# A change to a kernel

A Trainium2 kernel in raw Bass. Each change is traced through the code before it is run; then its result is given, and at the end why.

## The inputs

From the reference program:

~~~python
D_MODEL = 1024
BATCH = 1
SEQ = 256
DEPTH = 1
HEAD_DIM = 64
A_HEADS = 8
B_HEADS = 8
N_SELF_HEADS = A_HEADS + B_HEADS
W_A = A_HEADS * HEAD_DIM
W_B = B_HEADS * HEAD_DIM
MOBA_BLOCK = 256
MOBA_TOPK = 3
MOBA_Q_CHUNK = 64
Q_BLOCK = 128
DSA_KV_RANK = 256
IDX_HEADS = 8
IDX_DIM = 32
DSA_TOPK = 256
REL_BUCKETS = 32
REL_MAX_DIST = 128
X_HEADS = 4
W_X = X_HEADS * HEAD_DIM
MEM_LEN = 256
N_GROUPS = 4
EXPERTS_PER_GROUP = 8
N_EXPERTS = N_GROUPS * EXPERTS_PER_GROUP
EXPERT_TOPK = 2
D_EXPERT = 512
MOE_BLOCK = 256
EPS = 1e-6
NEG = -1e30
OFF_AQ = 0
OFF_AK = OFF_AQ + W_A
OFF_AV = OFF_AK + W_A
OFF_BQ = OFF_AV + W_A
OFF_CKV = OFF_BQ + W_B
OFF_IQ = OFF_CKV + DSA_KV_RANK
OFF_IK = OFF_IQ + IDX_HEADS * IDX_DIM
OFF_IW = OFF_IK + IDX_DIM
OFF_GA = OFF_IW + IDX_HEADS
OFF_GB = OFF_GA + D_MODEL
IN_COLS = OFF_GB + D_MODEL
kernel_name = 'hybrid_moba_dsa_hmoe_block'
_drawn_inputs = setup_inputs
def setup_inputs(seed: int = 0) -> dict:
    key = jax.random.key(seed)
    ks = jax.random.split(key, 26)
    def nrm(k, shape, scale):
        return jax.random.normal(k, shape, jnp.float32) * scale
    def gain(k, shape):
        return 1.0 + 0.02 * jax.random.normal(k, shape, jnp.float32)
    L = DEPTH
    return {
        'x': nrm(ks[0], (BATCH, SEQ, D_MODEL), 1.0),
        'mem': nrm(ks[1], (BATCH, MEM_LEN, D_MODEL), 1.0),
        'rel_bias': nrm(ks[2], (REL_BUCKETS, N_SELF_HEADS), 0.5),
        'final_norm': gain(ks[3], (D_MODEL,)),
        'norm_mix': gain(ks[4], (L, D_MODEL)),
        'w_in': nrm(ks[5], (L, D_MODEL, IN_COLS), D_MODEL ** -0.5),
        'ckv_norm': gain(ks[6], (L, DSA_KV_RANK)),
        'w_uk': nrm(ks[7], (L, DSA_KV_RANK, W_B), DSA_KV_RANK ** -0.5),
        'w_uv': nrm(ks[8], (L, DSA_KV_RANK, W_B), DSA_KV_RANK ** -0.5),
        'w_oa': nrm(ks[9], (L, W_A, D_MODEL), W_A ** -0.5),
        'w_ob': nrm(ks[10], (L, W_B, D_MODEL), W_B ** -0.5),
        'w_out': nrm(ks[11], (L, D_MODEL, D_MODEL), D_MODEL ** -0.5),
        'norm_x': gain(ks[12], (L, D_MODEL)),
        'mem_norm': gain(ks[13], (L, D_MODEL)),
        'wq_x': nrm(ks[14], (L, D_MODEL, W_X), D_MODEL ** -0.5),
        'wk_x': nrm(ks[15], (L, D_MODEL, W_X), D_MODEL ** -0.5),
        'wv_x': nrm(ks[16], (L, D_MODEL, W_X), D_MODEL ** -0.5),
        'wo_x': nrm(ks[17], (L, W_X, D_MODEL), W_X ** -0.5),
        'norm_moe': gain(ks[18], (L, D_MODEL)),
        'w_group': nrm(ks[19], (L, D_MODEL, N_GROUPS), D_MODEL ** -0.5),
        'b_group': nrm(ks[20], (L, N_GROUPS), 0.01),
        'w_router': nrm(ks[21], (L, D_MODEL, N_EXPERTS), D_MODEL ** -0.5),
        'b_router': nrm(ks[22], (L, N_EXPERTS), 0.01),
        'w1': nrm(ks[23], (L, N_EXPERTS, D_MODEL, D_EXPERT), D_MODEL ** -0.5),
        'w3': nrm(ks[24], (L, N_EXPERTS, D_MODEL, D_EXPERT), D_MODEL ** -0.5),
        'w2': nrm(ks[25], (L, N_EXPERTS, D_EXPERT, D_MODEL), D_EXPERT ** -0.5),
    }
def setup_inputs(seed=0):
    import zlib
    import numpy as np
    out = dict(_drawn_inputs(seed))
    spreads = {}
    factors = {'final_norm': 9.034,
     'ckv_norm': 4.828,
     'norm_x': 4.887,
     'mem_norm': 4.769,
     'b_group': 33.496,
     'b_router': 43.473,
     'norm_moe': 8.0}
    for name, (base, spread) in spreads.items():
        noise = np.random.default_rng([zlib.crc32(name.encode()), seed]).standard_normal(out[name].shape)
        drawn = base * np.exp(spread * noise) if base else spread * noise
        out[name] = jnp.asarray(drawn.astype(out[name].dtype))
    for name, factor in factors.items():
        out[name] = (out[name] * factor).astype(out[name].dtype)
    return out
~~~

## The kernel

This version passes the check below. Parts that the changes do not touch are left out, as marked.

~~~python
import math
from contextlib import ExitStack
import numpy as np
import concourse.bass as bass
from concourse import mybir
ALU = mybir.AluOpType
ACT = mybir.ActivationFunctionType
AX_X = mybir.AxisListType.X
F32 = mybir.dt.float32
F32R = mybir.dt.float32r
I32 = mybir.dt.int32
BF16 = mybir.dt.bfloat16
# ... lines 13 to 23 left out
W_X = X_HEADS * HD
GROUPS, PER_GROUP = 4, 8
EXPERTS = GROUPS * PER_GROUP
D_E = 512
FC = D_E // P
N_RT = GROUPS + EXPERTS
RT_ROWS = 64
EPS = 1e-6
NEG = -1e30
TAKEN = -3e38
SCALE = HD ** -0.5
C_AQ, C_AK, C_AV, C_BQ = (i * W_HEADS for i in range(4))
C_CKV = 4 * W_HEADS
C_IQ = C_CKV + RANK
C_IK = C_IQ + IDX_HEADS * IDX_DIM
C_GA = C_IK + IDX_DIM + IDX_HEADS
C_GB = C_GA + D
SLOTS = 32
SHARE = P // SLOTS
STEPS = EXPERTS // SHARE
ROUNDS = T // SLOTS
RING = 3
MOE_SLOTS = [7, 1, 2, 0, 8, 3, 9, 4, 5, 6, 10]
MOE_RING = len(MOE_SLOTS)
EXTRA_UNIT = 3
# ... lines 49 to 54 stand in the diff
MOE_CHUNKS = 12
FIRST_GATHERS = [(6, (0,)), (7, (1,)), (2, (2, 3)), (3, (4, 5)), (6, (6, 7))]
UNROLL = 2
TURNS = STEPS // UNROLL
TURN_CHUNKS = UNROLL * MOE_CHUNKS
ALL_UNITS = STEPS * MOE_CHUNKS
K_ID, K_CAUSAL, K_SLOT = 0, P, 4 * P
K_KEPT = K_SLOT + SLOTS
K_LT, K_ONE = K_KEPT, K_KEPT + P
K_N = K_ONE + P
FAR = 1024
def shape_constants():
    c = np.zeros((P, K_N), np.float32)
    p = np.arange(P)[:, None]
    i = np.arange(P)[None, :]
    c[:, K_ID:K_ID + P] = p == i
    c[:, K_LT:K_LT + P] = np.where(p == i, -FAR, p < i)
    c[:, K_ONE:K_ONE + P] = 1.0
    c[:, K_CAUSAL:K_CAUSAL + P] = np.where(i > p, NEG, 0.0)
    c[:, K_CAUSAL + P:K_CAUSAL + 3 * P] = np.where(np.arange(T)[None, :] > p + P, NEG, 0.0)
    c[:, K_SLOT:K_SLOT + SLOTS] = np.arange(SLOTS) - FAR
    dist = T - 1 - np.arange(T + P)
    exact = BUCKETS // 2
    b = np.zeros((BUCKETS, T + P), np.float32)
    for m, n in enumerate(dist):
        if n < 0:
            continue
        if n >= exact:
            n = min(exact + int(math.log(n / exact) / math.log(MAX_DIST / exact) * (BUCKETS - exact)), BUCKETS - 1)
        b[n, m] = 1.0
    below = np.broadcast_to(np.where(dist < 0, NEG, 0.0).astype(np.float32), (2 * HEADS, T + P))
    return c, b, np.ascontiguousarray(below)
JOBS = (["iq", "ikw", "ckv", "aq0", "aq1", "ckvT", "ak0", "ak1", "av0", "av1"]
        + [f"ga{i}" for i in range(4)]
        + ["bq0", "bq1", "kb0", "kb1", "vb0", "vb1", "gb0", "gb1", "oa0", "oa1", "gb2", "oa2", "gb3", "oa3"]
        + [f"ob{i}" for i in range(4)] + ["km"]
        + [f"out{i}" for i in range(4)] + ["qx0", "qx1", "vm", "ox0", "ox1"]
        + [f"xo{i}" for i in range(4)])
CHUNKS = ["ckv_iq", "aq", "ak", "av", "ga0", "ga1", "bq", "uk_uv", "gb0", "gb1",
          "oa", "ob", "kx_qx", "out0", "out1", "vx_ox"]
CHUNK_SLOT = [c % RING for c in range(len(CHUNKS) - 1)] + [6]
LAST_JOB = {"ckv_iq": "ckv", "aq": "aq1", "ak": "ak1", "av": "av1", "ga0": "ga1", "ga1": "ga3",
            "uk_uv": "vb1", "bq": "bq1", "gb0": "gb1", "gb1": "gb3", "oa": "oa3", "ob": "ob3", "out0": "out1",
            "out1": "out3", "kx_qx": "qx", "vx_ox": "xo3"}
PARTS = {"uk_uv": 2, "out0": 2, "out1": 2, "kx_qx": 2, "vx_ox": 2}
assert CHUNK_SLOT[-1] == MOE_SLOTS[-2]
SPLITS = (["iq", "ikw", "ckv", "aq0", "aq1", "ak0", "ak1", "av0", "av1"] + [f"ga{i}" for i in range(4)]
          + ["bq0", "bq1", "gb0", "gb1", "oa0", "oa1", "gb2", "oa2", "gb3", "oa3"]
          + [f"ob{i}" for i in range(4)] + ["km"] + [f"out{i}" for i in range(4)] + ["qx", "vm"])
assert SPLITS.index("qx") % 2 == EARLY_HALF[8] and SPLITS[-1] == "vm"
# ... lines 105 to 110 stand in the diff
    return by_pool, sum((n in POOL_LOW) == by_pool for n in SPLITS[:SPLITS.index(name) + 1])
def landed(name):
    c = CHUNKS.index(name)
    s = CHUNK_SLOT[c]
    return s, 16 * sum(PARTS.get(CHUNKS[i], 1) for i in range(c + 1) if CHUNK_SLOT[i] == s)
def front_parts(s):
    return sum(PARTS.get(name, 1) for name, slot in zip(CHUNKS, CHUNK_SLOT) if slot == s)
def ring_place(q):
    return q - 1 if q > EXTRA_UNIT else q
def unit_landed(q):
    i = ring_place(q)
    s = MOE_SLOTS[i % MOE_RING]
    return s, 16 * (front_parts(s) + i // MOE_RING + 1)
def again_landed(j):
    i = (ALL_UNITS - 1 - AGAIN_RING + j % AGAIN_RING) % MOE_RING
    s = MOE_SLOTS[i]
    first_time = len(range(i, ALL_UNITS - 1, MOE_RING))
    return s, 16 * (front_parts(s) + first_time + j // AGAIN_RING + 1)
def decoder_layer(nc, x, mem, rel_bias, final_norm, norm_mix, w_in, ckv_norm, w_uk, w_uv, w_oa, w_ob,
                  w_out, norm_x, mem_norm, wq_x, wk_x, wv_x, wo_x, norm_moe, w_group, b_group,
                  w_router, b_router, w1, w3, w2, consts, buckets, below, out):
    with ExitStack() as ctx:
        def sb(name, shape, dt=F32):
            return ctx.enter_context(nc.sbuf_tensor(name, shape, dt))
        def sem(name):
            return ctx.enter_context(nc.semaphore(name))
        with ExitStack() as early:
            assert CHUNK_SLOT[CHUNKS.index("uk_uv")] == 1
# ... lines 139 to 153 left out
        with ExitStack() as early:
            h_high, h_low = (early.enter_context(nc.sbuf_tensor(f"h_{p}", [P, KD, T], F32R)) for p in ("high", "low"))
        slot_last = sb("slot_last", [P, SLOT])
        with ExitStack() as early:
            mT_high, mT_low = (early.enter_context(nc.sbuf_tensor(f"mT_{p}", [P, KD, T], F32R)) for p in ("high", "low"))
# ... lines 159 to 262 left out
        slot_in = [sem(f"slot_in{i}") for i in range(MOE_RING)]
        extra_in = sem("extra_in")
        early_half_in = {q: sem(f"early_half_in{q}") for q in EARLY_HALF}
        early_pair_in = {q: sem(f"early_pair_in{q}") for q in EARLY_PAIR}
# ... lines 267 to 275 left out
        split_high = sem("split_high")
        low_set = (sem("low_set_v"), sem("low_set_p"))
# ... lines 278 to 290 left out
        resid_set = sem("resid_set")
        xs_done, xmax_set, xexp_set, xprob_set = (
            sem("xs_done"), sem("xmax_set"), sem("xexp_set"), sem("xprob_set"))
        xpT_done, xpT_copied_a, xpT_copied_v = sem("xpT_done"), sem("xpT_copied_a"), sem("xpT_copied_v")
        xresid_set = sem("xresid_set")
        router_set, xturned, xT_copied = sem("router_set"), sem("xturned"), sem("xT_copied")
        rows_done, rows_copied = sem("rows_done"), sem("rows_copied")
        logits_done, rank_done, count_done, count_read, qscale_set = (
            sem("logits_done"), sem("rank_done"), sem("count_done"), sem("count_read"), sem("qscale_set"))
        rexp_asked, rexp_set = sem("rexp_asked"), sem("rexp_set")
        routed, most_set = sem("routed"), sem("most_set")
        sel_set, xe_done, xe_copied, selwT_done, selwT_copied = (
            sem("sel_set"), sem("xe_done"), sem("xe_copied"), sem("selwT_done"), sem("selwT_copied"))
        silu_set, act_set, actT_done, actT_copied = (
            sem("silu_set"), sem("act_set"), sem("actT_done"), sem("actT_copied"))
        y_left_done, y_copied_a, y_copied_v, added = (
            sem("y_left_done"), sem("y_copied_a"), sem("y_copied_v"), sem("added"))
        summed, again_done, fsq, frstd_set, out_written = (
            sem("summed"), sem("again_done"), sem("fsq"), sem("frstd_set"), sem("out_written"))
        left_weighted, left_set = sem("left_weighted"), sem("left_set")
        var_left_set, last_half_in = sem("var_left_set"), sem("last_half_in")
        out_set = [sem(f"out_set{t}") for t in range(TT)]
        dve_step, pool_step = sem("dve_step"), sem("pool_step")
        sel_made, moved = sem("sel_made"), sem("moved")
        exact_in, exact_set = sem("exact_in"), sem("exact_set")
# ... lines 316 to 321 stand in the diff
            j = JOBS.index(name)
            return j % 2, j // 2 + 1
        def job_computed(eng, name):
            b, n = job(name)
            eng.wait_ge(proj_done[b], n)
            return ps[:, b, :]
        def job_evacuated(eng, name):
            b, n = job(name)
            eng.wait_ge(proj_free[b], n)
        def evacuates(ins, name):
            ins.then_inc(proj_free[job(name)[0]], 1)
        def chunk(name):
            return ring[CHUNK_SLOT[CHUNKS.index(name)]]
        def w512(name):
            return chunk(name).rearrange("p (k n) -> p k n", k=KD)
        def halves(name):
            return chunk(name).rearrange("p (a k n) -> p a k n", a=2, k=KD)
        def weights(name):
            if name in ("iq", "ckv"):
                return "ckv_iq", halves("ckv_iq")[:, ("iq", "ckv").index(name)]
            if name in ("km", "qx"):
                return "kx_qx", halves("kx_qx")[:, ("km", "qx").index(name)]
            if name == "vm":
                return "vx_ox", halves("vx_ox")[:, 0]
            stem, i = name[:-1], int(name[-1])
            if stem in ("oa", "ob"):
                return stem, chunk(stem).rearrange("p (k n) -> p k n", k=4)[:, :, 256 * i:256 * i + 256]
            if stem == "out":
                return f"out{i // 2}", halves(f"out{i // 2}")[:, i % 2]
            c = f"{stem}{i // 2}" if stem in ("ga", "gb") else stem
            return c, w512(c)[:, :, 256 * (i % 2):256 * (i % 2) + 256]
        def part(buf, name):
            k, n = (KD, IKW) if name == "ikw" else weights(name)[1].shape[1:]
            return buf[:, SPLITS.index(name) % 2, 0:k * n].rearrange("p (k n) -> p k n", k=k)
        def pieces(name, buf):
            dst = part(buf, name)
            if name != "ikw":
                return [(weights(name)[1], dst)]
            keys = w_ikw[:, :, 0:IDX_DIM].unsqueeze(2).to_broadcast([P, KD, 3, IDX_DIM])
            return [(keys, dst[:, :, 0:3 * IDX_DIM].rearrange("p k (j d) -> p k j d", j=3)),
                    (w_ikw[:, :, IDX_DIM:], dst[:, :, 3 * IDX_DIM:])]
        def chunk_landed(eng, name):
            s, v = landed(name)
            eng.wait_ge(slot_in[s], v)
        def weights_landed(eng, name):
            if name == "ikw":
                eng.wait_ge(ikw_in, 16)
            else:
# ... lines 370 to 375 stand in the diff
        def low_weights(eng, name):
            eng.wait_ge(split_high, SPLITS.index(name) + 1)
            for (src, low), (_, high) in zip(pieces(name, w_low), pieces(name, w_high)):
                m = eng.tensor_tensor(low, src, high.bitcast(F32), ALU.subtract)
            m.then_inc(low_set[low_parts(name)[0]], 1)
        w_in2, w_out2 = w_in[0], w_out[0]
        block = ctx.enter_context(nc.Block())
        @block.sync
        def _(sp):
            def cols(c0, n):
                return w_in2.rearrange("(k p) n -> p k n", p=P)[:, :, c0:c0 + n]
            def chunk_done(name):
                if name in SPLITS:
                    weights_split(sp, SPLITS[SPLITS.index(name) - 1])
                    weights_split(sp, name)
                else:
                    job_computed(sp, name)
            def fill(name, parts, at=0):
                c = CHUNKS.index(name)
                s = CHUNK_SLOT[c]
                if s < RING and c >= RING:
                    chunk_done(LAST_JOB[CHUNKS[c - RING]])
                for src in parts:
                    n = src.shape[1] * src.shape[2]
                    dst = chunk(name)[:, at:at + n].rearrange("p (k n) -> p k n", n=src.shape[2])
                    sp.dma_start(dst, src).then_inc(slot_in[s], 16)
# ... lines 402 to 413 left out
            sp.dma_start(halves("ckv_iq")[:, 1], cols(C_CKV, 256)).then_inc(slot_in[0], 16)
# ... lines 415 to 456 left out
            def load(q):
                step, j = q // MOE_CHUNKS, q % MOE_CHUNKS
                s = MOE_SLOTS[ring_place(q) % MOE_RING]
                if q == 0:
                    for i, signal in enumerate((first_unit_in, slot_in[s])):
                        load_slice(0, 0, i, SLICE // 2, ring[s][:, i * SLOT // 2:(i + 1) * SLOT // 2], signal)
                elif step == 0 and j < 8:
                    load_slice(j % 2, 0, j // 2, SLICE, ring[s], slot_in[s])
                elif step == STEPS - 1 and j in (8, 9):
                    e = step * SHARE + 2 * (j - 8)
                    sp.dma_start(ring[s].rearrange("p (e n) -> p e n", e=2),
                                 expert_weights[2][:, e:e + 2, 0:2 * SLICE]).then_inc(slot_in[s], 16)
                elif step == STEPS - 1 and j == 10:
                    load_slice(2, step * SHARE, 2, SLICE, ring[s], slot_in[s])
                elif step == STEPS - 1 and j == 11:
                    for c in range(2):
                        n = 3 * SLICE + 512 * c
                        sp.dma_start(ring[s].rearrange("p (e c n) -> p c e n", e=SHARE, c=2)[:, c],
                                     expert_weights[2][:, step * SHARE:(step + 1) * SHARE,
                                                       n:n + 512]).then_inc(last_half_in if c else slot_in[s], 16)
                else:
                    load_unit(j // SHARE, step * SHARE + j % SHARE, s, slot_in[s])
# ... lines 479 to 483 left out
            def load_pair(q, half, signal):
                matrix, i = q % 2, q // 2
                at = slice(half * SLOT // 2, (half + 1) * SLOT // 2)
                src = expert_weights[matrix][:, 2 * half:2 * half + 2, i * SLICE:(i + 1) * SLICE]
                sp.dma_start(ring[MOE_SLOTS[ring_place(q)]][:, at].rearrange("p (e n) -> p e n", e=2), src).then_inc(signal, 16)
            def load_early_pair(q):
                assert CHUNK_SLOT[CHUNKS.index(weights(EARLY_PAIR[q])[0])] == MOE_SLOTS[ring_place(q)]
                weights_split(sp, EARLY_PAIR[q])
                load_pair(q, 0, early_pair_in[q])
            out_columns = w_out2.rearrange("(k p) n -> p k n", p=P)
            sp.wait_ge(s_done, 4)
            sp.wait_ge(o_done, 4)
            load(0)
            fill("kx_qx", [w[0].rearrange("(k p) n -> p k n", k=KD) for w in (wk_x, wq_x)])
            sp.wait_ge(s_read, 8)
            fill("vx_ox", [wo_x[0].rearrange("(k p) n -> p k n", p=P)], at=2048)
            fill("out0", [out_columns[:, :, 0:256], out_columns[:, :, 256:512]])
            fill("out1", [out_columns[:, :, 512:768], out_columns[:, :, 768:1024]])
            load_early_pair(4)
            assert MOE_SLOTS[0] == 7
            for i in range(1, MOE_RING):
                s = MOE_SLOTS[i]
                if i == EXTRA_ASKED:
                    sp.wait_ge(s_done, 8)
                    sp.wait_ge(o_done, 8)
                    sp.wait_ge(merge_added, 4)
                    load_slice(EXTRA_UNIT % 2, 0, EXTRA_UNIT // 2, SLICE, slot_extra, extra_in)
                    load_early_pair(1)
                if s < RING or s == 6:
                    chunk_done(LAST_JOB[[c for c, slot in zip(CHUNKS, CHUNK_SLOT) if slot == s][-1]])
# ... lines 514 to 526 stand in the diff
                else:
                    load(q)
                if s == 1:
                    load_half(11, EARLY_HALF[11], early_half_in[11])
                    load_early_pair(2)
                elif s == 3:
                    weights_split(sp, "vm")
                    for early in (10, 8, 9):
                        load_half(early, EARLY_HALF[early], early_half_in[early])
            for q in range(MOE_RING + 1, ALL_UNITS):
                i = ring_place(q) - MOE_RING
                if i == 0:
                    sp.wait_ge(first_half_used, 1)
                    s = MOE_SLOTS[0]
                    sp.dma_start(ring[s][:, 0:SLOT // 2].unsqueeze(1),
                                 expert_weights[0][:, SHARE:SHARE + 1, 0:SLOT // 2]).then_inc(refill_in, 16)
                    sp.wait_ge(chunk_used, 1)
                    sp.dma_start(ring[s][:, SLOT // 2:].unsqueeze(1),
                                 expert_weights[0][:, SHARE:SHARE + 1, SLOT // 2:]).then_inc(slot_in[s], 16)
                    continue
                sp.wait_ge(chunk_used, (i if i < EXTRA_UNIT else i + 1) + 1)
                load(q)
            sp.dma_start(fgain, final_norm.rearrange("(a d) -> a d", a=1).to_broadcast([P, D])).then_inc(fgain_in, 16)
            def load_again(turn, expert):
                for j in range(TURN_CHUNKS):
# ... lines 552 to 555 left out
                    load_unit(j % MOE_CHUNKS // SHARE, e, s, slot_in[s])
# ... lines 557 to 573 left out
        def _(pe):
# ... lines 575 to 612 left out
                return m
            def rows(name, w, src, tiles, c0, n):
                o = begin(name)
                kk = w.shape[1]
                for i, t in enumerate(tiles):
                    for k in range(kk):
                        m = pe.matmul(o[:, i * n:(i + 1) * n], src[:, k, t * P:(t + 1) * P], w[:, k, c0:c0 + n],
                                      start=(k == 0), stop=(k == kk - 1))
                end(m, name)
                return m
            def split_columns(name, src, ready=None):
                o = begin(name)
                wh, wl = part(w_high, name), part(w_low, name)
                kk = wh.shape[1]
                for low in range(2):
                    if low:
                        weights_split(pe, name)
                    else:
                        pe.wait_ge(split_high, SPLITS.index(name) + 1)
                    for i in range(2):
                        c = slice(i * P, i * P + P)
                        for k in range(kk):
                            if ready and i + low == 0:
                                ready(k)
                            for x_ in (src[:1] if low else src):
# ... lines 638 to 643 stand in the diff
                wh, wl = part(w_high, name), part(w_low, name)
                for low in range(2):
                    if low and between:
                        between()
                    if low:
                        weights_split(pe, name)
                    else:
                        pe.wait_ge(split_high, SPLITS.index(name) + 1)
                    for t in range(TT):
                        for k in range(KD):
                            if ready and t + low == 0:
                                ready(k)
                            if inside and t + low == 0 and k == KD // 2:
                                inside()
                            for x_ in (src[:1] if low else src):
                                m = pe.matmul(o[:, t * 256:(t + 1) * 256], x_[:, k, t * P:(t + 1) * P],
# ... lines 660 to 665 stand in the diff
                    pe.matmul(ps[:, 6, 0:P], score[:, 0:P], score[:, 0:P], start=True, stop=True)
            pe.wait_ge(zeros_set, 1)
            keep_warm(16)
            pe.wait_ge(ident_in, 16)
            gains_turned()
            turn(xn, xn_set)
            def bias_row():
                pe.wait_ge(tab_in, 48)
                pe.matmul(ps[0:2 * HEADS, 7, 0:3 * P], rel_sb[:], one_hot, start=True, stop=True).then_inc(biasrow_done, 1)
            def late_gains():
                pe.wait_ge(late_gains_in, 16 * 3)
                pe.transpose(ps[:, 6, P:P + 3 * KD], late_gain_rows,
                             ident[0:3 * KD, 0:3 * KD]).then_inc(late_gains_turned, 1)
            o = begin("iq")
            wh, wl = part(w_high, "iq"), part(w_low, "iq")
            for j, (w, x_) in enumerate(((wh, h_high), (wl, h_high), (wh, h_low))):
                for k in range(KD):
                    if k == 0 and j < 2:
                        pe.wait_ge((iq_first_high, iq_first_low)[j], 1)
                    if k == KD // 2 and j == 0:
                        pe.wait_ge(split_high, 1)
                    if k == KD // 2 and j == 1:
                        weights_split(pe, "iq")
                    if k == 2 and j == 2:
                        bias_row()
# ... lines 691 to 701 left out
            pe.wait_ge(split_high, SPLITS.index("ikw") + 1)
            wh, wl = part(w_high, "ikw"), part(w_low, "ikw")
            for j, (w, x_) in enumerate(((wh, h_high), (wh, h_low), (wl, h_high))):
                if j == 2:
                    weights_split(pe, "ikw")
# ... lines 707 to 813 left out
            def first_of_b():
                o = begin("ob0")
                pe.wait_ge(split_high, SPLITS.index("ob0") + 1)
# ... lines 817 to 827 left out
                weights_split(pe, "ob0")
# ... lines 829 to 850 left out
            split_columns("km", (mT_high, mT_low))
# ... lines 852 to 859 left out
            def query_products(c, o, ks, low=False):
                for k in ks:
                    if not low and c == 0:
                        h_ready(2)(k)
                    for x_ in ((tT_high,) if low else (tT_high, tT_low)):
                        m = pe.matmul(o[:, 0:T], (qx_low if low else qx_high)[:, k, c * P:c * P + P], x_[:, k, :],
                                      start=(k == 0 and not low and x_ is tT_high), stop=(low and k == KD - 1),
# ... lines 867 to 869 left out
            pe.wait_ge(split_high, SPLITS.index("qx") + 1)
            query_products(0, q0, range(4))
            turn_residual(3)
            weights_split(pe, "qx")
            query_products(0, q0, range(4), low=True)
            q1 = begin("qx1")
            query_products(1, q1, range(4))
            query_products(1, q1, range(4), low=True)
            for c, o in ((0, q0), (1, q1)):
                query_products(c, o, range(4, 6))
                query_products(c, o, range(4, 6), low=True)
            query_products(0, q0, range(6, KD))
            end(query_products(0, q0, range(6, KD), low=True), "qx0")
            query_products(1, q1, range(6, KD))
            end(query_products(1, q1, range(6, KD), low=True), "qx1")
            wo = chunk("vx_ox")[:, 2048:4096].rearrange("p (k n) -> p k n", k=2)
            job_evacuated(pe, "km")
# ... lines 887 to 1081 left out
                                m = down_matmul(c, f, e, w[e][:, f, 512 * c:512 * c + 512])
                                if c == 1 and f == FC - 1:
                                    m.then_inc(chunk_used, 1)
                        if c == 0:
                            m.then_inc(y_left_done, 1)
                pe.wait_ge(selwT_copied, it + 2)
                for c in range(2):
                    pe.wait_ge((y_copied_a, y_copied_v)[c], it + 2)
                    for t in range(TT):
                        m = pe.matmul(ps[:, 2 * t + c, :], selwT[:, t * P:(t + 1) * P], y_sb[:, 512 * c:512 * c + 512],
                                      start=False, stop=True, skip_group_check=True)
                        if slices_out and c + t < 2:
                            m.then_inc(summed, 1)
                m.then_inc(added, 1)
            for signal in (added, actT_done, selwT_done):
                pe.sem_inc(signal, 1)
            pe.sem_inc(xe_done, 2)
            for it in range(STEPS):
                def unit(j):
                    if it * MOE_CHUNKS + j == EXTRA_UNIT:
                        pe.wait_ge(extra_in, 16)
                        return slot_extra
                    s, value = unit_landed(it * MOE_CHUNKS + j)
                    pe.wait_ge(slot_in[s], value)
                    if it == 0 and j in EARLY_PAIR:
# ... lines 1107 to 1112 stand in the diff
                        pe.wait_ge(refill_in, 16)
                    return ring[s]
                expert_step(it, unit, slices_in=(it == 0), slices_out=(it == STEPS - 1))
                if it == 0:
                    pe.wait_ge(most_set, 1)
                    fullest = pe.value_load(most_i[0:1, 0:1], min_val=0, max_val=T)
            with pe.If(fullest > SLOTS):
                with pe.Fori(1, ROUNDS) as r:
                    with pe.If(fullest > r * SLOTS):
                        with pe.Fori(0, TURNS) as g:
                            for u in range(UNROLL):
                                def unit_again(j):
                                    s, value = again_landed(u * MOE_CHUNKS + j)
                                    per_turn = 16 * (TURN_CHUNKS // AGAIN_RING)
                                    pe.wait_ge(slot_in[s], (g + (r - 1) * TURNS) * per_turn + value)
                                    return ring[s]
                                expert_step((g + r * TURNS) * UNROLL + u, unit_again)
                pe.matmul(ps[0:1, 6, 0:1], ident[:, 0:1], ident[:, 0:1], start=True, stop=True).then_inc(again_done, 1)
        @block.scalar
        def _(act):
            def square(src, n, t, junk, signal):
                return act.activation(junk, src, ACT.Square, accum_out=ssq[:, n, t:t + 1]).then_inc(signal, 1)
            def scaled(src, n, t):
                return act.activation(xn[:, t, :].rearrange("p (k q) -> p k q", k=KD),
                                      src.rearrange("p (q k) -> p k q", k=KD), ACT.Copy, scale=rstd[:, n, t:t + 1])
            def split_turned(n, b, g, high):
                act.wait_ge(turn_done, 4 * n + b + 1)
                for k in range(2 * b, 2 * b + 2):
                    m = act.activation(high[:, k, :], turned[:, k, :], ACT.Copy, scale=gain[:, g, k:k + 1])
                m.then_inc(h_high_set, 1)
# ... lines 1143 to 1149 stand in the diff
                m.then_inc(split_high, 1)
            def after(name):
                u = SPLITS.index(name) + 2
                if u < len(SPLITS):
                    split_weights(u)
            def copy_job(name, dst, src=None):
                o = job_computed(act, name)
                evacuates(act.activation(dst, o if src is None else src(o), ACT.Copy), name)
            for t in range(TT):
                act.wait_ge(x_in[t], 16)
                square(x_sb[:, t, :], 0, t, xn[:, t, :], squares[t])
            for i, signal in enumerate((iq_first_high, split_high)):
                act.wait_ge(iq_in[i], 16)
                act.activation(by_depths(part(w_high, "iq"), i), by_depths(weights("iq")[1], i), ACT.Copy).then_inc(signal, 1)
            act.wait_ge(gain0_set, 1)
            for b in range(2, 4):
                split_turned(0, b, 0, h_high)
            split_weights(1)
            copy_job("iq", iqT[:].rearrange("p a b -> p (a b)"))
            after("iq")
            o = job_computed(act, "ikw")
            act.activation(ikT[2 * IDX_DIM:3 * IDX_DIM, :], o[2 * IDX_DIM:3 * IDX_DIM, 0:T], ACT.Copy)
            act.activation(ikT[3 * IDX_DIM:, :], o[2 * IDX_DIM:3 * IDX_DIM, 0:T], ACT.Copy).then_inc(keys_set, 1)
            act.wait_ge(keys_set, 2)
            act.wait_ge(iw_scaled, 1)
            act.sem_inc(proj_free[job("ikw")[0]], 1)
            after("ikw")
# ... lines 1177 to 1182 left out
            o = job_computed(act, "ckv")
            for t in range(TT):
                square(o[:, t * RANK:(t + 1) * RANK], 4, t, xn[:, 1, 512 + t * RANK:512 + (t + 1) * RANK], csq_done)
            after("ckv")
# ... lines 1187 to 1201 left out
            for name, buf in (("aq", aqT), ("ak", akT)):
                for i in range(2):
                    copy_job(f"{name}{i}", pair(buf, i))
                    after(f"{name}{i}")
                if name == "aq":
                    for b in range(4):
                        split_turned(1, b, 1, mT_high)
                    o = job_computed(act, "ckvT")
# ... lines 1210 to 1231 left out
            def gate_job(branch, i):
                o = job_computed(act, f"{branch}{i}")
# ... lines 1234 to 1236 left out
            def evacuate_job(name):
                if name[0] == "g":
                    gate_job(name[:2], int(name[2]))
                elif name[0] == "b":
                    copy_job(name, pair(bqT, int(name[2])))
            for i in range(2):
                copy_job(f"av{i}", av[:, :, 256 * i:256 * i + 256], by_rows)
                after(f"av{i}")
                if i == 0:
                    exps(0)
            for n in range(1, 9):
                if n == 4:
                    act.wait_ge(exact_set, 1)
                    copy_job("kb0", pair(kbT, 0))
                    copy_job("kb1", pair(kbT, 1))
                    copy_job("vb0", vb[:, 0, :])
                    copy_job("vb1", vb[:, 1, :])
                ahead, between = STEP_JOBS[n]
                if ahead:
                    evacuate_job(ahead)
                    after(ahead)
                copy_probT(n - 1)
                if n < 8:
                    exps(n)
                if between:
                    evacuate_job(between)
                copy_o(n - 1)
                if between:
                    after(between)
                if n == 2:
                    chunk_landed(act, "uk_uv")
                    act.activation(latent_w[:, 1], chunk("uk_uv")[:, 0:2048].rearrange("p (a k n) -> p a k n", a=2, k=2), ACT.Copy)
                    job_evacuated(act, "ckvT")
                    act.activation(latent_x_high[:], ckvT[:], ACT.Copy).then_inc(latent_high, 1)
            for i in range(4):
# ... lines 1272 to 1289 stand in the diff
                act.wait_ge(xmax_set, h + 1)
                for t in range(TT):
                    m = act.activation(xprob[:, h, t, :], ps[:, 2 + h, t * MEM:(t + 1) * MEM], ACT.Exp,
                                       scale=qscale[:, t:t + 1], bias=xnmax[:, h, t:t + 1],
                                       accum_out=xsum[:, h, t:t + 1])
                m.then_inc(xexp_set, 1)
            def cross_copy(h):
                act.wait_ge(xpT_done, h + 1)
                act.activation(xprobT[:, h].rearrange("p a b -> p (a b)"), ps[:, 6, :], ACT.Copy).then_inc(xpT_copied_a, 1)
            cross_exp(0)
            cross_exp(1)
            cross_exp(2)
            cross_exp(3)
            cross_copy(0)
            copy_job("vm", vm.rearrange("p a b -> p (a b)"))
            cross_copy(2)
            for c in range(2):
                copy_job(f"ox{c}", oxT[:].rearrange("p a b -> p (a b)")[:, c * T:(c + 1) * T], lambda o: o[:, 0:T])
            for i in range(4):
                act.wait_ge(xturned, i + 1)
                act.activation(xT[:, 4 * (i % 2):4 * (i % 2) + 4, (i // 2) * P:(i // 2 + 1) * P],
                               ps[:, 2 + i, :].rearrange("p (k t) -> p k t", k=4), ACT.Copy).then_inc(xT_copied, 1)
                if i == 1:
                    square(x_sb[:, 0, :], 3, 0, xn[:, 0, :], squares[0])
            act.wait_ge(rows_done, 1)
# ... lines 1315 to 1359 left out
        def _(dve):
# ... lines 1361 to 1372 left out
            def split_turned(i, b, g, high, low):
# ... lines 1374 to 1377 left out
                for k in range(2 * b, 2 * b + 2):
                    m = dve.scalar_tensor_tensor(low[:, k, :], turned[:, k, :], gain[:, g, k:k + 1],
                                                 high[:, k, :].bitcast(F32), ALU.mult, ALU.subtract)
                m.then_inc(h_low_set, 1)
            def after(name):
                u = SPLITS.index(name) + 2
                if u < len(SPLITS) and SPLITS[u] not in POOL_LOW:
                    low_weights(dve, SPLITS[u])
# ... lines 1386 to 1407 left out
            low_weights(dve, SPLITS[1])
# ... lines 1409 to 1415 left out
            o = job_computed(dve, "ikw")
# ... lines 1417 to 1419 left out
            after("iq")
            after("ikw")
# ... lines 1422 to 1427 left out
            for b in range(2):
                dve.wait_ge(relu_set, b + 1)
                for h in range(4):
# ... lines 1431 to 1439 left out
                    else:
                        m.then_inc(idx_added, 1)
                        dve.wait_ge(idx_added, 1)
                        after("ckv")
# ... lines 1444 to 1448 left out
            for i in range(TOPK // 8):
# ... lines 1450 to 1457 left out
                if i % 2:
                    after(("aq0", "aq1", "ak0", "ak1")[i // 2])
# ... lines 1460 to 1493 left out
            def split_o(n):
                dve.wait_ge(o_copied, n + 1)
                high, low = oA if n < 4 else oB
                dve.tensor_tensor(low[:, n % 4, :].rearrange("p (t c) -> p t c", t=TT), ps[:, 6:8, 3 * P:4 * P],
# ... lines 1498 to 1501 left out
            def evacuate_a(name):
                if name and name[:2] == "oa":
                    o = job_computed(dve, name)
# ... lines 1505 to 1507 left out
            after("av0")
            normalise(0)
            after("av1")
            for n in range(1, 9):
# ... lines 1512 to 1515 left out
                    logits(n)
                if ahead:
                    after(ahead)
                if n < 8:
                    normalise(n)
                if n == 5:
                    dve.wait_ge(gates_set, 1)
                evacuate_a(between)
                split_o(n - 1)
                if between:
                    after(between)
                if n == 2:
                    dve.wait_ge(latent_high, 1)
                    dve.tensor_tensor(latent_w[:, 0], chunk("uk_uv")[:, 0:2048].rearrange("p (a k n) -> p a k n", a=2, k=2),
                                      latent_w[:, 1].bitcast(F32), ALU.subtract)
                    dve.tensor_tensor(latent_x_low[:], ckvT[:], latent_x_high[:].bitcast(F32),
                                      ALU.subtract).then_inc(latent_low, 1)
            dve.wait_ge(gates_set, 2)
            for i in range(4):
                o = job_computed(dve, f"ob{i}")
                evacuates(dve.tensor_tensor(pair(gb, i), o, pair(gb, i), ALU.mult), f"ob{i}")
                job_evacuated(dve, f"ob{i}")
                job_evacuated(dve, f"oa{i}")
                dve.tensor_tensor(pair(ga, i), pair(ga, i), pair(gb, i), ALU.add).then_inc(merge_added, 1)
                after(f"ob{i}")
# ... lines 1541 to 1546 stand in the diff
                evacuates(dve.tensor_tensor(part_x, shaped(o), part_x, ALU.add), name)
                job_evacuated(dve, name)
                dve.sem_inc(signal, 1)
            dve.wait_ge(small_in, 16 * 5)
            dve.memset(w_rt[:, :, N_RT:], 0.0)
            dve.tensor_tensor(both_halves, ident[:, 0:N_RT], ident[:, RT_ROWS:RT_ROWS + N_RT], ALU.add)
# ... lines 1553 to 1562 stand in the diff
            split_turned(2, 3, 2, tT_high, tT_low)
            after("out3")
            for t in range(TT):
                dve.wait_ge(rstd_set[t], 3)
            dve.tensor_scalar(qscale[:], rstd[:, 2, :], SCALE, None, ALU.mult).then_inc(qscale_set, 1)
            dve.wait_ge(qscale_set, 1)
            def cross_max(h):
                dve.wait_ge(xs_done, h + 1)
                then(dve.tensor_reduce(xnmax[:, h, :], ps[:, 2 + h, :].rearrange("p (t m) -> p t m", t=TT), AX_X,
                                       ALU.max, negate=True))
                dve.tensor_tensor(xnmax[:, h, :], xnmax[:, h, :], qscale[:], ALU.mult).then_inc(xmax_set, 1)
            def cross_normalise(h):
                dve.wait_ge(xexp_set, h + 1)
                then(dve.reciprocal(xrec[:, h, :], xsum[:, h, :]))
                for t in range(TT):
                    m = dve.tensor_scalar(xprob[:, h, t, :], xprob[:, h, t, :], xrec[:, h, t:t + 1], None, ALU.mult)
                m.then_inc(xprob_set, 1)
            def cross_copy(h):
                dve.wait_ge(xpT_done, h + 1)
                dve.tensor_copy(xprobT[:, h].rearrange("p a b -> p (a b)"), ps[:, 7, :]).then_inc(xpT_copied_v, 1)
            cross_max(0)
            cross_max(1)
            cross_normalise(0)
            cross_max(2)
            cross_normalise(1)
# ... lines 1588 to 1764 left out
~~~

## The check

Each version is built for the chip and then run in the instruction-level simulator with its race detector on. The run must end, and the outputs must be finite and agree with the reference within bounds. A version can fail by a data race, a semaphore race, a deadlock, NaN or inf, wrong values, a read of memory that it has not written, or a refusal by the build. The simulator fills memory that was never written with NaN and refuses most reads of bytes that still belong to an earlier tile.

## Change 1, to the kernel above

~~~diff
--- before.py
+++ after.py
@@ -49,6 +49,7 @@
 EXTRA_ASKED = 1
 EARLY_HALF = {8: 0, 9: 0, 10: 0, 11: 1}
 EARLY_PAIR = {4: "km", 1: "out0", 2: "out2"}
+LOW_ROWS_UNIT = 5
 AGAIN_RING = 8
 SLOT = 4096
 SLICE = SLOT // SHARE
@@ -105,6 +106,7 @@
 STEP_JOBS = [("av0", "av1"), ("ga0", "ga1"), ("ga2", "ga3"), ("bq0", "bq1"), (None, "gb0"), ("gb1", "oa0"),
              ("oa1", "gb2"), ("oa2", "gb3"), ("oa3", None)]
 POOL_LOW = ()
+HIGH_READ = ["km", "out0", "out1", "out2", "out3"]
 IKW = 3 * IDX_DIM + IDX_HEADS
 def low_parts(name):
     by_pool = name in POOL_LOW
@@ -316,6 +318,7 @@
         first_done, first_copied = sem("first_done"), sem("first_copied")
         ikw_in = sem("ikw_in")
         latent_high, latent_low = sem("latent_high"), sem("latent_low")
+        high_used, low_rows_in = sem("high_used"), sem("low_rows_in")
         iw_turned, keys_set, iw_scaled = sem("iw_turned"), sem("keys_set"), sem("iw_scaled")
         chunk_asked = sem("chunk_asked")
         def job(name):
@@ -370,6 +373,8 @@
                 chunk_landed(eng, weights(name)[0])
         def by_depths(buf, i):
             return buf[:, KD // 2 * i:KD // 2 * i + KD // 2, :]
+        def high_read(eng, name):
+            eng.wait_ge(high_used, HIGH_READ.index(name) + 1)
         def weights_split(eng, name):
             by_pool, n = low_parts(name)
             eng.wait_ge(low_set[by_pool], n)
@@ -514,13 +519,18 @@
                 elif s == 3:
                     job_computed(sp, "qx1")
                 elif s == 8:
+                    high_read(sp, "out3")
+                    load_pair(LOW_ROWS_UNIT, 1, low_rows_in)
                     job_computed(sp, "out3")
                 elif s in (4, 5, 9):
                     job_computed(sp, "vm")
                 elif s == 10:
                     sp.wait_ge(rows_done, TT)
                 q = i if i < EXTRA_UNIT else i + 1
-                if q in EARLY_PAIR:
+                if q == LOW_ROWS_UNIT:
+                    assert s == 8
+                    load_pair(q, 0, slot_in[s])
+                elif q in EARLY_PAIR:
                     load_pair(q, 1, slot_in[s])
                 elif q in EARLY_HALF:
                     load_half(q, 1 - EARLY_HALF[q], slot_in[s])
@@ -638,6 +648,8 @@
                                 m = pe.matmul(o[:, i * T:(i + 1) * T], (wl if low else wh)[:, k, c], x_[:, k, :],
                                               start=(i + k + low == 0 and x_ is src[0]), stop=(low == 1 and k == kk - 1),
                                               skip_group_check=True)
+                    if not low and name in HIGH_READ:
+                        m.then_inc(high_used, 1)
                 end(m, name)
             def split_rows(name, src, ready=None, between=None, inside=None):
                 o = begin(name)
@@ -660,6 +672,8 @@
                                               (wl if low else wh)[:, k, :],
                                               start=(t + k + low == 0 and x_ is src[0]), stop=(low == 1 and k == KD - 1),
                                               skip_group_check=True)
+                    if not low and name in HIGH_READ:
+                        m.then_inc(high_used, 1)
                 end(m, name)
             def keep_warm(n):
                 for _ in range(n):
@@ -1107,6 +1121,8 @@
                         pe.wait_ge(early_pair_in[j], 16)
                     if it == 0 and j in EARLY_HALF:
                         pe.wait_ge(early_half_in[j], 16)
+                    if it == 0 and j == LOW_ROWS_UNIT:
+                        pe.wait_ge(low_rows_in, 16)
                     if it == 0 and j == 0:
                         pe.wait_ge(first_unit_in, 16)
                     if it == 1 and j == 0:
@@ -1143,7 +1159,10 @@
             def split_weights(u):
                 name = SPLITS[u]
                 weights_landed(act, name)
-                if u >= 2:
+                if u >= 2 and SPLITS[u - 2] in HIGH_READ:
+                    high_read(act, SPLITS[u - 2])
+                    weights_split(act, SPLITS[u - 2])
+                elif u >= 2:
                     job_computed(act, SPLITS[u - 2])
                 for src, dst in pieces(name, w_high):
                     m = act.activation(dst, src, ACT.Copy)
@@ -1272,18 +1291,16 @@
                 after(f"ob{i}")
                 act.wait_ge(merge_added, i + 1)
                 act.activation(pair(h_high, i), pair(ga, i), ACT.Copy).then_inc(merge_high, 1)
+            after("km")
             copy_job("km", kmT.rearrange("p a b -> p (a b)"))
-            after("km")
             act.wait_ge(small_in, 16 * 5)
             for i in range(4):
-                if i < 3:
-                    after(f"out{i}")
+                after(f"out{i}")
                 if i:
                     split_turned(2, i - 1, 2, tT_high)
             act.wait_ge(resid_set, 4)
             square(x_sb[:, 0, :], 2, 0, xn[:, 0, :], squares[0])
             split_turned(2, 3, 2, tT_high)
-            after("out3")
             for c in range(2):
                 copy_job(f"qx{c}", qxT[:, c, :], lambda o: o[:, 0:T])
             def cross_exp(h):
@@ -1541,6 +1558,7 @@
                 dve.wait_ge(merge_high, i + 1)
                 dve.tensor_tensor(pair(h_low, i), pair(ga, i), pair(h_high, i).bitcast(F32),
                                   ALU.subtract).then_inc(merged_set, 1)
+            job_computed(dve, "km")
             after("km")
             def add_residual(name, part_x, signal, shaped=lambda o: o):
                 o = job_computed(dve, name)
@@ -1553,10 +1571,11 @@
             dve.tensor_tensor(w_rt[:, :, 0:N_RT], w_rt[:, :, 0:N_RT],
                               gain[:, 4, :].unsqueeze(2).to_broadcast([P, KD, N_RT]), ALU.mult).then_inc(router_set, 1)
             for i in range(4):
+                if i < 3:
+                    job_computed(dve, f"out{i}")
+                    after(f"out{i}")
                 add_residual(f"out{i}", x_sb[:, :, 256 * i:256 * i + 256], resid_set,
                              lambda o: o.rearrange("p (t n) -> p t n", t=TT))
-                if i < 3:
-                    after(f"out{i}")
                 if i:
                     split_turned(2, i - 1, 2, tT_high, tT_low)
             square(x_sb[:, 1, :], 2, xn[:, 1, :])
~~~

### Trace

1. Hunks in order.
- Constants: `LOW_ROWS_UNIT = 5`, and `HIGH_READ` naming km and out0 to out3.
- Semaphores `high_used` and `low_rows_in`; helper `high_read`, which waits `high_used >= index + 1`.
- Sync queue at `s == 8`: half 1 of unit 5 is loaded after `high_read(sp, "out3")`, half 0 after `job_computed(sp, "out3")`.
- `split_columns` and `split_rows`: the last matmul of the high pass increments `high_used`.
- Tensor `unit(j)`: extra wait on `low_rows_in`.
- Scalar `split_weights`: for predecessors in `HIGH_READ`, `job_computed` becomes `high_read` plus `weights_split`.
- Scalar order: `after("km")` precedes the km copy, and `after("out3")` moves into the loop.
- Vector: `job_computed` for km and out0 to out2 before each `after`; `after(f"out{i}")` moves before `add_residual`.

2. Indices. In `SPLITS`, ob3 is 26, km 27, out0 to out3 are 28 to 31, qx 32, vm 33. The buffers `w_high` and `w_low` alternate by index % 2: km 1, out0 0, out1 1, out2 0, out3 1, qx 0, vm 1. `after(name)` splits index + 2, so `after("km")` splits out1 (29) and `after("out3")` splits vm (33).

3. Does `high_used` count correctly? The increment sits inside `for low in range(2)` under `if not low`, once per job. In `JOBS` the order is km 32, out0 33, out1 34, out2 35, out3 36, matching `HIGH_READ` values 1 to 5. The matmul carrying it is the last of the high pass, and the Trainium skill (TensorE: Matmul & The Clock Gate) says matmuls complete in program order, so all earlier reads of that pass are finished. The calls for the out jobs are in left-out lines; only `split_columns("km", ...)` is printed. Nothing printed contradicts one call per out job.

4. Can Scalar overwrite `w_high` while it is still read? At u = 29 it writes half 1, which held km. Readers were the Tensor high pass, covered by `high_used >= 1`, and the Vector subtraction for km, covered by `weights_split(act, "km")`, i.e. `low_set[0] >= 28`. The low pass selects `(wl if low else wh)`, so it does not touch `w_high`. The middle trip u = 31 writes half 1 over out1 with `high_used >= 3` and `low_set[0] >= 30`. The last, u = 33, writes half 1 over out3 with `high_used >= 5` and `low_set[0] >= 32`. For u = 28 the predecessor ob3 still takes `job_computed`. Both kinds of reader are covered.

5. Is `w_low` still safe, now that `split_high` no longer implies the whole earlier job? Vector writes low out1 over km after the added `job_computed(dve, "km")`, low out2 after `job_computed` of out0, low out3 after out1, and low qx after out2. Low vm comes from `after("out3")` following the loop, where `add_residual("out3")` has already called `job_computed`. All five overwrites have an explicit completion wait on the writing engine.

6. Does another engine lose an order it inherited? The sync queue uses `weights_split` for chunk reuse and early loads. Low out1 still implies km computed, low out2 implies out0 computed, and so on, through step 5. A chunk is read by the Scalar copy and by the Vector subtraction; the latter waits for `split_high`, so `low_set` covers both. Scalar's `copy_job("km")` and `copy_job("qx...")` wait for themselves. Its `tT_high` writes wait on `turn_done`.

7. Deadlock around km. Scalar at `after("km")` needs chunk out0 landed, already required for split 28, the km high pass, and low km. Split 27 came from `after("ob2")` on both engines. Bank 0 for km needs ob2 freed, done by Vector in the merge loop. Vector then waits for km in full, which needs nothing from Scalar beyond split 28. Out1 uses bank 0 and needs the km copy, which Scalar performs after its split; split 29 depends only on chunk out0, the km high pass and low km. No cycle.

8. Deadlock in the out loop.
- i = 0: Scalar split 30 needs the out0 high pass. Vector waits for out0, then `split_high >= 31`, then adds the residual and frees bank 1 for out2.
- i = 1: Scalar split 31 needs the out1 high pass; Vector's low out3 follows, then residual 1. Both then take turned block 0, which needs only residual 0, Tensor and, for Vector, Scalar's part of that block.
- i = 2: Scalar split 32 needs the out2 high pass and comes before its block 1. Vector's low qx needs split 32, then frees out2.
- i = 3: Scalar split 33 needs the out3 high pass. That pass needs bank 0 free from out1 (i = 1), split 32 by count (out3's own, i = 1) and no later Scalar work.

Could a `turn_residual` inside a high pass close a cycle? Its position is in left-out lines. Even block 2 inside out3's high pass would need `resid_set` 3, which needs split 33 by count (qx) from Scalar's i = 2, ahead of the blocking wait. The cycle does not form there either.

9. `vm` split earlier: `weights_landed(act, "vm")` needs two parts in slot 6. The printed second part is issued before out0 and out1, ahead of any blocked ring wait; the other fill is left out but is counted by `PARTS`.

10. Unit 5. `ring_place(5)` = 4 and `MOE_SLOTS[4]` = 8, so the assertion holds at i = 4. `load_pair(5, h, ...)` picks matrix 1, slice 2, experts 2h and 2h+1, into elements 2048h to 2048h+2047. This equals the old `load_slice(1, 0, 2, ...)` by expert order. `slot_in[8]` still rises by 16, so `unit_landed` gives 16 and later values keep their phase. The other half uses its own semaphore, waited at `low_rows_in, 16` in `unit(5)` for `it == 0`. The two pieces of unit 5 do not share a count.

11. What lies in the upper half of slot 8? The printed allocation puts `h_high` then `h_low`, each 8 x 256 x 4 = 8192 bytes, where `slot_last` of 16384 bytes follows. That slot 8 is `slot_last` is not printed, but its old wait on out3, the last reader of the merged `h`, fits. The upper 8192 bytes are then `h_low`. Its last read is in out3's high pass, since the low pass uses `src[:1]`, i.e. `h_high`. `high_read(sp, "out3")` follows that read, and half 0 over `h_high` still waits for the finished job. Vector's `h_low` writes precede Tensor's reads.

12. Weighing. No fault was found; the counts, orders and layouts close on printed lines apart from the out calls, the place of `turn_residual`, the other fill of slot 6 and the slot 8 mapping. The riskiest new access is the DMA into the upper half of slot 8 during out3's low pass, closed by `for x_ in (src[:1] if low else src)` with `high_read(sp, "out3")`. Next is Scalar's early `w_high` overwrite, closed by `high_read` plus `weights_split`. The forecast is a pass.

Verdict before the run: it passes the check (chance of passing: 88 in 100).

### Result

The version passed the check.

## Why change 1 passed

A near version failed with a data race:

~~~text
RaceCondition: Single-core race (core 0)
WRITE(w_high) without proper synchronization with prior op READ(w_high) which is DVE instruction #226, but this WRITE is only synchronized with DVE instructions through #225.
Prior Instruction I-5053 : DVE TensorTensor wait:S[split_high]>=30 out=[dt.float32r@w_low_set+2048:[[4096, 128], [1, 2048]]] in=[dt.float32@slots_own_set+6144:[[12288, 128], [1, 2048]], dt.float32@w_high_set+2048:[[4096, 128], [1, 2048]]] op=AluOpType.subtract  update:S[low_set_v]++1
[cut]
~~~

From that version to this one:

~~~diff
--- before.py
+++ after.py
@@ -1162,4 +1162,5 @@
                 if u >= 2 and SPLITS[u - 2] in HIGH_READ:
                     high_read(act, SPLITS[u - 2])
+                    weights_split(act, SPLITS[u - 2])
                 elif u >= 2:
                     job_computed(act, SPLITS[u - 2])
~~~

The easiest place to break was the early reuse of `w_high`. Each half has two readers: Tensor's high pass, and Vector's subtraction in `low_weights`. Before the change, `job_computed` covered both, because a finished job includes the low pass, and that pass waits in `weights_split` for the subtraction. `high_used` counts only the high pass, which waits for `split_high` but not in `weights_split`, so for out1 it says nothing about Vector's subtraction. The line `weights_split(act, SPLITS[u - 2])` restores the second order.

The near version lacks exactly that line. Its message names a Vector TensorTensor waiting `split_high` >= 30, reading `w_high` at +2048 and writing `w_low`. The count 30 is out1 (index 29, half 1), that is, its subtraction. The message does not print the write's own instruction. It is likely Scalar's split of out3 (index 31, same half), made after `high_used` >= 3 alone. In the passing version it also waits for `low_set[0]` >= 30, the increment carried by that very subtraction.

The rule comes from the code and the message: an overwrite must be ordered after every reader, and a signal from one reader does not cover a reader on another engine unless the signalling engine had waited for that other read before its signal, as Tensor does in `weights_split` before a finished job. `w_low` is kept by the added `job_computed(dve, ...)` lines for low out1, out2, out3 and qx, and by the call already in `add_residual` for low vm; their removal was not run.

On a chip. No chip run of this version is shown, and a pass in the simulator leaves that open.

The trace in hindsight. The forecast was right. Step 4 decided it: it named both readers of `w_high` and gave each its wait, with `low_set[0]` >= 28, 30 and 32, which recount correctly. Step 3 and step 8 rested on left-out lines: the calls for the out jobs and the place of `turn_residual`. Step 9 rested on an unprinted fill of slot 6. Step 11 guessed that slot 8 is `slot_last` and that its upper half overlays `h_low`, and took the sources of the out jobs from unseen calls. The pass settles, for this simulated run, that these doubts led to no reported race, deadlock or wrong value. It does not confirm the guessed layout itself.

To carry over. When a wait for a finished job is replaced by a signal from only its first pass, list every reader of the buffer to be overwritten, including the engine that derives a second operand from it, and check that each is covered by a wait.
